# A change to a kernel

A Trainium2 kernel in raw Bass. Each change is traced through the code before it is run; then its result is given, and at the end why.

## The inputs

From the reference program:

~~~python
D_MODEL = 1024
BATCH = 1
SEQ = 128
DEPTH = 4
DEC_BATCH = 1
DEC_SEQ = 256
PAST_LEN = 128
GRID_W = 64
N_MIXERS = 3
N_GDN = (DEPTH + 2) // 3
N_GQA = (DEPTH + 1) // 3
N_MLA = DEPTH // 3
GDN_HEADS = 8
GDN_DK = 128
GDN_DV = 128
GDN_CONV = 5
GDN_CHUNK = 64
GDN_QKV = GDN_HEADS * (2 * GDN_DK + GDN_DV)
GDN_IN = GDN_QKV + GDN_HEADS * GDN_DV + 4 * GDN_HEADS
DT_MIN = 0.001
DT_MAX = 0.1
GQA_HEADS = 8
GQA_KV_HEADS = 2
GQA_GROUP = GQA_HEADS // GQA_KV_HEADS
GQA_HEAD_DIM = 128
GQA_IN = (GQA_HEADS + 2 * GQA_KV_HEADS) * GQA_HEAD_DIM
MLA_HEADS = 8
MLA_Q_LORA = 512
MLA_KV_LORA = 256
MLA_NOPE = 128
MLA_ROPE = 64
MLA_V = 128
MLA_IN = MLA_Q_LORA + MLA_KV_LORA + MLA_ROPE
N_EXPERTS = 16
N_GROUPS = 4
EXPERTS_PER_GROUP = N_EXPERTS // N_GROUPS
GROUP_SCORE_TOPK = 2
TOP_K = 2
D_EXPERT = 256
ROPE_THETA = 10000.0
Q_BLOCK = 128
ALPHA = (2 * DEPTH) ** 0.25
BETA_INIT = (8 * DEPTH) ** -0.25
NORM_EPS = 1e-6
kernel_name = "hybrid_flow_trunk_ctx_prefix_step"
~~~

The reference program's inputs, by name, type and shape:

~~~text
x_prompt: float32 [1, 128, 1024]
x_sample: float32 [1, 256, 1024]
state_gdn: float32 [1, 2, 2, 8, 128, 128]
cache_gqa_k: float32 [1, 1, 128, 2, 128]
cache_gqa_v: float32 [1, 1, 128, 2, 128]
cache_mla_ckv: float32 [1, 1, 128, 256]
cache_mla_krope: float32 [1, 1, 128, 64]
c: float32 [1, 1024]
c_ctx: float32 [1024]
w_ada: float32 [4, 1024, 6144]
b_ada: float32 [4, 6144]
ln_mix_g: float32 [4, 1024]
ln_mix_b: float32 [4, 1024]
ln_ffn_g: float32 [4, 1024]
ln_ffn_b: float32 [4, 1024]
gdn_w_in: float32 [2, 1024, 4128]
gdn_conv: float32 [2, 5, 3072]
gdn_a_log: float32 [2, 2, 8]
gdn_dt_bias: float32 [2, 2, 8]
gdn_norm_g: float32 [2, 128]
gdn_w_out: float32 [2, 1024, 1024]
gqa_w_in: float32 [1, 1024, 1536]
gqa_q_norm: float32 [1, 128]
gqa_k_norm: float32 [1, 128]
gqa_w_out: float32 [1, 1024, 1024]
mla_w_in: float32 [1, 1024, 832]
mla_q_norm: float32 [1, 512]
mla_kv_norm: float32 [1, 256]
mla_w_q_up: float32 [1, 512, 1536]
mla_w_kv_up: float32 [1, 256, 2048]
mla_w_out: float32 [1, 1024, 1024]
router_w: float32 [1024, 16]
router_b: float32 [16]
moe_w_gate: float32 [4, 16, 1024, 256]
moe_w_up: float32 [4, 16, 1024, 256]
moe_w_down: float32 [4, 16, 256, 1024]
~~~

## The kernel

This version passes the check below. Parts that the changes do not touch are left out, as marked.

~~~python
from collections import namedtuple
from contextlib import ExitStack
import numpy as np
import concourse.bass as bass
from concourse import mybir
F32 = mybir.dt.float32
F32R = mybir.dt.float32r
I32 = mybir.dt.int32
ALU = mybir.AluOpType
ACT = mybir.ActivationFunctionType
AX = mybir.AxisListType
P = 128
D = 1024
KT = D // P
CTX, LAT = 128, 256
T = CTX + LAT
# ... lines 17 to 26 left out
NE, NG, EPG = 16, 4, 4
# ... lines 28 to 35 left out
ADA_UNITS = 6 * D * KT // UNIT
EXPERT = 3 * KT * DE
# ... lines 38 to 44 left out
OUT_BANKS = (6, 7, 0, 1)
# ... lines 46 to 52 left out
MLA_UPS = {6 * _p - 1 + _turn: (_p + 1, _jobs) for _p in range(3)
           for _turn, _jobs in enumerate([(0,), (1,), (2,), (3, 4), (5, 6), (7,)])}
GQA_PIECES = {}
for _p in range(3):
    for _turn, (_t, _k0, _k1) in enumerate([(0, 0, 3), (0, 3, 6), (0, 6, 8), (1, 0, 4), (1, 4, 8)]):
        GQA_PIECES[6 * _p - 1 + _turn] = (6 + 2 * _p + _t, _k0, _k1)
# ... lines 59 to 67 left out
    "gqa": [UNIT] * 6 + OUT_UNITS,
    "mla": [UNIT] * 3 + [KT * P] + [3 * 4 * P, 2 * 4 * P] * 4 + OUT_UNITS,
# ... lines 70 to 77 stand in the diff
    if _x == 0:
        MOE_STEPS.append(("W", 0, 0))
    if _x in (4, 5):
# ... lines 81 to 96 stand in the diff
MOE_UNITS = [(j, e, part) for kind, j, e in MOE_STEPS if kind in "UD" for part in ((0, 1) if kind == "U" else (2,))]
PIECE = UNIT // 2
PIECES = EXPERT // PIECE
SPLITS = 3
MOE_FOLLOW, MOE_PIECE_OF = [("g", 0, m, None) for m in range(4)], {}
_open, _p = [], 0
for _kind, _j, _e in MOE_STEPS:
    if _kind in "UD":
        for _k in range(4 if _kind == "U" else 2):
            MOE_FOLLOW.append(("P", _j, _e, _p))
            MOE_PIECE_OF[_kind, _j, _e, _k] = _p
            _p += 1
            if _p == 1:
                MOE_FOLLOW.append(("r", 0, 0, None))
                MOE_FOLLOW += [("g", 0, _m, None) for _m in range(4, 8)]
# ... lines 112 to 117 stand in the diff
        _open.append((_kind.lower(), _j, _e, None))
    elif _e == EPG - 1:
        _open.append(("y", _j, _e, None))
# ... lines 121 to 126 stand in the diff
for _l in range(DEPTH - 1):
    if _l:
        ADA_PLAN.append((("mixer", _l), 6))
# ... lines 130 to 136 left out
def gdn_order(l):
    order = [("w", 0, 0), ("w", 0, 1)]
    for h in range(H):
        for half in range(2):
            if h + 1 < H:
                order.append(("w", h + 1, half))
# ... lines 143 to 147 left out
def unit_plan():
# ... lines 149 to 154 left out
    for l, kind in enumerate(KINDS):
# ... lines 156 to 164 left out
        stage(("moe", l), PARTS * NE)
# ... lines 166 to 184 left out
def const_table():
    c = np.zeros((P, CONST_COLS), np.float32)
    def put(name, a):
# ... lines 188 to 206 left out
    for n in (P, P // 2):
# ... lines 208 to 219 left out
        put(f"cos{n}", np.tile(np.cos(ang), (copies, 1)))
        put(f"sin{n}", np.tile(np.sin(ang), (copies, 1)))
# ... lines 222 to 239 left out
SCAN_STEPS = [(0, 0), (1, 0), (0, 1), (1, 1), (0, 2), (0, 3)]
def both_tile(t, half):
    return 3 - t if half and t else t
def scan_plan():
    plan = {}
    for r, (seg, k) in enumerate(SCAN_STEPS):
        base, size = ((CTX, LAT), (0, CTX))[seg]
        chunks = size // CHUNK
        before = SCAN_STEPS.index((seg, k - 1)) if k else None
        for d in range(2):
            c0 = base + CHUNK * (k if d == 0 else chunks - 1 - k)
            t, half = c0 // P, c0 % P // CHUNK
            plan[r, d] = Step(seg, t, half, c0, 2 * seg + d, k == 0, k == chunks - 1, before, both_tile(t, half))
# ... lines 253 to 286 left out
def trunk(nc, I, O):
    unit_at, n_units = unit_plan()
    with ExitStack() as ctx:
        def sb(name, shape, dt=F32):
            return ctx.enter_context(nc.sbuf_tensor(name, shape, dt))
        def sem(name):
            return ctx.enter_context(nc.semaphore(name))
        def sems(names):
# ... lines 295 to 301 stand in the diff
        ada_row = sb("ada_row", [P, P])
        mod = sb("mod", [P, DEPTH, 6 * KT, 2])
        lnt = sb("lnt", [P, 2, T])
        lnr = sb("lnr", [P, 8])
        x_gb = sb("x_gb", [P, 2, DEPTH * 2 * KT])
        h_gb = sb("h_gb", [P, 2, 2, KT, 2])
        flags = sb("flags", [P, NG, 3], I32)
        SCRATCH = 20700
        with nc.sbuf_tensor("bufo", [P, KT, T], F32) as bufo, nc.sbuf_tensor("scratch", [P, SCRATCH], F32) as scratch:
            pass
        ps = ctx.enter_context(nc.psum_tensor("ps", [P, 8, 512], F32))
# ... lines 313 to 392 left out
        m_qr = c(2, T)
        m_kn = c(4, NK)
# ... lines 395 to 400 stand in the diff
        e_pick = sb("e_pick", [P, TT, 2 * P], F32R)
        spare = bufh[:, :, :].rearrange("p k t -> p (k t)")
        e_sg, e_hid = (spare[:, o:o + 2 * DE].rearrange("p (b c) -> p b c", b=2) for o in (PIECE, PIECE + 2 * DE))
        e_hs = sb("e_hs", [P, 3, 2, KT, P], F32R)
        x_pick = e_hs[:, 2, 0, 0:TT, :]
        x_put = e_hs[:, 2, 1, 0:TT, :].rearrange("p a b -> p (a b)")
        x_yhi, x_ylo = (e_hs[:, 1, half, :, :].rearrange("p k c -> p (k c)") for half in range(2))
        e_whi, e_wlo = sb("e_whi", [P, SPLITS, PIECE], F32R), sb("e_wlo", [P, SPLITS, PIECE], F32R)
        e_cs = sb("e_cs", [P, 2, EPG])
        e_sidrow = lnt[:, 0, :]
        e_rs = sb("e_rs", [P, 2, TT * NE])
        rows = lnt[:, 1, :].rearrange("p (n e) -> p n e", n=8)
        e_rt = [rows[:, n, :] for n in range(8)] + [e_rs[:, n, :] for n in range(2)]
        e_sid = sb("e_sid", [P, 3, TT])
        e_cnt = sb("e_cnt", [P, NG])
# ... lines 416 to 424 left out
        chain_v, chain_a, chain_p = sems("chain_v chain_a chain_p")
# ... lines 426 to 449 left out
        F = moe_sems("f_")
        X = moe_sems("x_")
        x_w = sem("x_w")
        tiles_at, n_tiles = {}, 0
        for l, kind in enumerate(KINDS):
# ... lines 455 to 512 left out
        def _(sp):
# ... lines 514 to 522 left out
            for n, pair in enumerate(START_PAIRS):
                for x in range(2):
                    load(I["w_ada"][2 * pair + x], 2 * n + x)
                if n == 1:
                    sp.dma_start(bufx[:, :, :], I["x"]).then_inc(x_in, 16)
# ... lines 528 to 573 left out
            sp.dma_start(O["y"], bufx[:, :, :]).then_inc(y_out, 16)
# ... lines 575 to 578 left out
        def _(pe):
# ... lines 580 to 595 left out
            def project(l, stage, first, n, rhs, banks, wait_bank, tiles=None):
# ... lines 597 to 612 left out
            def out_part(l, t, k0, k1):
                u, banks = unit_at["out", l] + t // 2, OUT_BANKS
                if k0 == 0:
# ... lines 616 to 619 left out
                    if t >= len(banks):
                        pe.wait_ge(r_ready, KT * l + t - len(banks) + 1)
# ... lines 622 to 629 left out
            def layer_norm(n, rbuf, sqbuf, residual, stage=None):
                def column_sums(buf, ready):
                    for k in range(KT):
                        ready(k)
                        g = k % 4
                        last = mm(ps[32 * g:32 * g + 32, 5, 0:T], ones[:, 0:32], buf[:, k, :],
                                  start=(k < 4), stop=(k >= 4))
                    return last
                column_sums(rbuf, residual).then_inc(mean_mm, 1)
                pe.wait_ge(mean_taken, n + 1)
                mm(ps[:, 6, 0:T], C("fold"), lnt[:, 0, :], start=True, stop=True).then_inc(mean_all, 1)
                if stage:
                    ada_pair(*stage, 0)
                column_sums(sqbuf, lambda k: pe.wait_ge(squared, 4 * n + k // 2 + 1)).then_inc(var_mm, 1)
                pe.wait_ge(var_taken, n + 1)
                for t in range(TT):
                    last = mm(ps[:, 2, 2 * t:2 * t + 2], lnt[:, 1, P * t:P * t + P], C("fold")[:, 0:2],
                              start=True, stop=True)
                last.then_inc(var_tok, 1)
                pe.wait_ge(root_ready, n + 1)
                for t in range(TT):
                    last = mm(ps[:, 6, P * t:P * t + P], lnr[:, 4 + t:5 + t].to_broadcast([P, P]), ident,
                              start=True, stop=True)
                last.then_inc(root_all, 1)
                if stage:
                    ada_pair(*stage, 1)
# ... lines 656 to 894 left out
            def scan(l, h):
# ... lines 896 to 903 left out
                def ks(r):
                    for d in range(2):
                        s = SCAN[r, d]
                        if s.before is not None:
                            pe.wait_ge(s_done, hh * 10 + S_ORDER[s.before, d] + 1)
# ... lines 909 to 1196 left out
            def gather_piece(l, pair, m):
# ... lines 1198 to 1207 left out
                for f in range(2):
                    ft = 2 * q + f
# ... lines 1210 to 1222 left out
            def gather_block(n, comb_cols):
                pe.wait_ge(X["pick"], n + 1)
                for half, part in enumerate((e_hi, e_lo)):
                    for q in range(2):
                        if half:
                            pe.wait_ge(X["ga_ev"], n * 4 + q + 1)
                        for ft in range(4 * q, 4 * q + 4):
                            for t in range(TT):
                                last = mm(ps[:, 5 + q, P * (ft % 4):P * (ft % 4) + P],
                                          part[:, t, P * ft:P * ft + P], x_pick[:, t, :],
# ... lines 1233 to 1238 left out
            def transpose_hidden(S, n, b):
                pe.wait_ge(S["hid"], n + 1)
# ... lines 1241 to 1250 left out
            def down(S, n, p, e, k):
                b = p % SPLITS
                pe.wait_ge(S["whi"], n + 1)
                pe.wait_ge(S["wlo"], n + 1)
                for y in range(2):
                    cols = slice(512 * y, 512 * y + 512)
                    last = split_products(ps[:, 3 + y, :], [e_hidT[:, e % 2, part, k, :] for part in range(2)],
# ... lines 1258 to 1277 stand in the diff
                pe.wait_ge(S["wlo"], n + 1)
                for m in range(2):
                    kt, cols = 2 * k + m, slice(512 * m, 512 * m + 512)
                    last = split_products(ps[:, e % 2, :], [e_hs[:, j, part, kt, :] for part in range(2)],
                                          e_whi[:, b, cols], e_wlo[:, b, cols], kt == 0, kt == KT - 1,
# ... lines 1283 to 1294 stand in the diff
                            more = pe.value_load(flags[0:1, g, b:b + 1], min_val=0, max_val=1)
                            with pe.If(more > 0):
                                gather_block(n, lambda t: comb[:, t, bass.ds(g * EPG, EPG)])
                                pe.wait_ge(X["ga_ev"], n * 4 + 4)
                                for e in range(EPG):
                                    for k in range(PIECES):
                                        p = PIECES * e + k
                                        if k < 4:
                                            gate_up(X, n * (EPG * PIECES) + p, p, 0, e, k)
                                        else:
                                            if k == 4:
                                                transpose_hidden(X, n * EPG + e, e % 2)
                                                pe.wait_ge(X["thi"], n * EPG + (e + 1))
# ... lines 1308 to 1314 stand in the diff
                                pe.sem_inc(X["ga"], 5)
                                pe.sem_inc(X["tr"], EPG)
                                pe.sem_inc(X["wfree"], EPG * PIECES)
                                pe.sem_inc(X["sc"], KT)
                with pe.Else():
# ... lines 1320 to 1322 left out
                    pe.sem_inc(X["wfree"], BLOCKS * EPG * PIECES)
                    pe.sem_inc(X["sc"], BLOCKS * KT)
            def moe(l):
# ... lines 1326 to 1328 left out
                for kt in range(KT):
                    wait_h(pe, 2 * l + 1, kt)
                    g = kt % 4
                    last = mm(ps[32 * g:32 * g + 32, 4, 0:T], router_w[:, kt, :], bufh[:, kt, :],
# ... lines 1333 to 1336 left out
                def token_tile(n):
# ... lines 1338 to 1341 left out
                    for m in range(4):
                        last = nc.tensor.transpose(ps[:, TOKEN_BANKS[n % len(TOKEN_BANKS)], P * m:P * m + P],
                                                   bufh[:, 4 * half + m, P * t:P * t + P], ident)
# ... lines 1345 to 1347 left out
                for t in range(TT):
                    last = mm(ps[:, 2, NE * t:NE * t + NE], lnt[:, 1, P * t:P * t + P], C("fold_experts"),
# ... lines 1350 to 1383 left out
                for kind, j, e in MOE_STEPS:
                    n = NE * l + EPG * j + e
                    if kind == "G":
                        gather_piece(l, j, e)
                    elif kind == "W":
                        pair_weights(l, j, comb)
                    elif kind == "U":
                        if e == 0 and j % 2 == 0:
                            pe.wait_ge(F["ga_ev"], 16 * l + 8 * (j // 2) + 8)
                        for k in range(4):
                            p = MOE_PIECE_OF["U", j, e, k]
                            gate_up(F, MOE_PIECES * l + p, p, HS_OF[j], e, k)
                    elif kind == "T":
# ... lines 1397 to 1399 left out
                    elif kind == "D":
# ... lines 1401 to 1403 left out
                            pe.wait_ge(flags_ready, l + 1)
                            crowded = pe.value_load(flags[0:1, 0, 2:3], min_val=0, max_val=1)
# ... lines 1406 to 1416 stand in the diff
            pe.wait_ge(params_in, 16)
            pe.wait_ge(cond_ready, 1)
# ... lines 1419 to 1422 left out
            for l, kind in enumerate(KINDS):
                {"gdn": gdn, "gqa": gqa, "mla": mla}[kind](l)
# ... lines 1425 to 1431 stand in the diff
            op = nc.scalar.activation
            a = Chain(act, chain_a)
            def copy(out, in_, **kw):
                return op(out, in_, ACT.Copy, **kw)
            def modulated(n, k, src):
                for seg, cols in enumerate((CTXS, LATS)):
                    last = op(bufh[:, k, cols], src[:, k, cols], ACT.Identity, scale=h_gb[:, n % 2, 0, k, seg:seg + 1],
                              bias=h_gb[:, n % 2, 1, k, seg:seg + 1])
                last.then_inc(h_act, 1)
            def first_modulated(k0, k1):
                for k in range(k0, k1):
                    for seg, cols in enumerate((CTXS, LATS)):
                        last = op(bufh[:, k, cols], bufx[:, k, cols], ACT.Identity, scale=mrow(0, 1, k, seg),
                                  bias=mrow(0, 0, k, seg))
                    last.then_inc(h_act, 1)
            def layer_norm(n, rbuf, sqbuf, stage=None):
                op(lnr[:, 7:8], C("eps"), ACT.Sqrt)
                act.wait_ge(mean_mm, n + 1)
                copy(lnt[:, 0, :], ps[:, 5, 0:T]).then_inc(mean_taken, 1)
                for q in range(4):
                    act.wait_ge(centred, 4 * n + q + 1)
                    op(sqbuf[:, 2 * q:2 * q + 2, :], rbuf[:, 2 * q:2 * q + 2, :], ACT.Square).then_inc(squared, 1)
                act.wait_ge(var_mm, n + 1)
                copy(lnt[:, 1, :], ps[:, 5, 0:T]).then_inc(var_taken, 1)
                act.wait_ge(var_tok, n + 1)
                sums = ps[:, 2, 0:2 * TT].rearrange("p (t c) -> p t c", t=TT)
                op(lnr[:, 0:TT], sums[:, :, 0], ACT.Sqrt, bias=C("eps")).then_inc(dev_ready, 1)
                if n % 2 == 0:
                    op(lnr[:, 7:8], C("eps"), ACT.Sigmoid)
                act.wait_ge(gb_ready, n + 1)
                for k in range(H_ACT):
                    act.wait_ge(normed, KT * n + k + 1)
                    if n + 1 < 2 * DEPTH:
                        modulated(n + 1, k, bufo)
                    else:
                        op(bufx[:, k, :], bufo[:, k, :], ACT.Identity, scale=ln_g[:, n, k:k + 1],
                           bias=ln_b[:, n, k:k + 1]).then_inc(h_act, 1)
            def head_raw(l, n, m):
# ... lines 1470 to 1478 left out
                copy(g_cin[:, m, 4 + CTX:4 + T], ps[:, bank, LATS]).then_inc(raw_in, 1)
# ... lines 1480 to 1516 left out
            def v_copy(l, n):
                nn = li_of[l] * H + n
                act.wait_ge(v_tr, nn + 1)
                copy(g_vt2[:, n % 2, :, :].rearrange("p t c -> p (t c)"), ps[:, 4, 0:T]).then_inc(kv_tok, 1)
# ... lines 1521 to 1535 left out
            def gdn(l):
                li = li_of[l]
                act.wait_ge(ab_mm, 2 * li + 1)
                copy(lnt[:, 0, :], ps[:, 4, 0:T]).then_inc(ab_act, 1)
# ... lines 1540 to 1570 left out
            def taken(hh, job):
                dst, bank = INVERSE_COPY[job], INVERSE[job][2]
                act.wait_ge(inv_mm, hh * JOBS + INVERSE_AT[job] + 1)
                copy(g_inv[dst].rearrange("p d t c -> p (d t c)"), ps[:, bank, 0:T // 2]).then_inc(inv_cp, 1)
            def cross_taken(hh):
                act.wait_ge(inv_mm, hh * JOBS + INVERSE_AT[13] + 1)
                copy(g_crossed.rearrange("p t c -> p (t c)"), ps[:, INVERSE[13][2], 0:TT * 32]).then_inc(inv_cp, 1)
# ... lines 1578 to 1642 left out
            def sweep(l, scale_of, fill, joint):
# ... lines 1644 to 1650 left out
                def head_out(h):
                    act.wait_ge(pv_mm, a0 + TT * h + TT)
                    copy(bufo[:, h, :], ps[:, 4, 0:T]).then_inc(oh_ev, 1)
# ... lines 1654 to 1671 left out
            def gqa_taken(pos):
# ... lines 1673 to 1675 left out
                if t < H:
                    copy(q_qkv[:, t, :], ps[:, bank, 0:T], scale=R("gqa_q")).then_inc(raw_ev, 1)
                else:
                    copy(q_qkv[:, t, :], ps[:, bank, 0:T]).then_inc(raw_ev, 1)
# ... lines 1680 to 1685 left out
            def gqa(l):
# ... lines 1687 to 1693 left out
                for kv in range(2):
# ... lines 1695 to 1697 left out
                    copy(q_vall[:, kv, 2:4, :], src[:, 1:3, :]).then_inc(vt_ev, 1)
# ... lines 1699 to 1723 left out
            def mla(l):
                def taken(n, bank):
                    if n < 4:
                        copy(m_c[:, n, :], ps[:, bank, 0:T], scale=R("mla_q")[:, n:n + 1]).then_inc(raw_ev, 1)
                    else:
                        copy(m_c[:, n, :], ps[:, bank, 0:T]).then_inc(raw_ev, 1)
# ... lines 1730 to 1735 left out
                copy(m_kr, ps[:, 2, 0:T]).then_inc(raw_ev, 1)
# ... lines 1737 to 1759 left out
            def gathered_piece(l, pair, m):
                at = 16 * l + 8 * pair + m
                half, q = divmod(m, 4)
                act.wait_ge(F["ga"], at + 1)
                slots = e_hs[:, 0:2] if pair == 0 else e_hs[:, 0:3:2]
                copy(slots[:, :, half, 2 * q:2 * q + 2, :].rearrange("p g f c -> p g (f c)"),
                     ps[:, 5 + q % 2, :].rearrange("p (g c) -> p g c", g=2)).then_inc(F["ga_ev"], 1)
            def gathered_block(n):
                for half in range(2):
                    for q in range(2):
                        act.wait_ge(X["ga"], n * 5 + 2 * half + q + 1)
                        copy(e_hs[:, 0, half, 4 * q:4 * q + 4, :].rearrange("p k c -> p (k c)"),
                             ps[:, 5 + q, :]).then_inc(X["ga_ev"], 1)
            def split_high(S, n, p, w):
                act.wait_ge(S["wfree"], n + 1)
                copy(e_whi[:, p % SPLITS, :], w).then_inc(S["whi"], 1)
            def gate_silu(S, used_pieces, e):
                act.wait_ge(S["wfree"], used_pieces)
                op(e_sg[:, e % 2, :], ps[:, e % 2, 0:DE], ACT.Silu).then_inc(S["sg"], 1)
            def hidden_t(S, n, e):
                act.wait_ge(S["tr"], n + 1)
# ... lines 1781 to 1790 stand in the diff
                act.wait_ge(rt_mm, l + 1)
                op(e_rt[0], ps[:, 2, 0:TT * NE], ACT.Sigmoid).then_inc(score_ready, 1)
                for n in range(2 * TT):
                    half, t = n // TT, n % TT
                    act.wait_ge(tk_mm, 2 * TT * l + n + 1)
                    copy(e_hi[:, t, 512 * half:512 * half + 512], ps[:, TOKEN_BANKS[n % len(TOKEN_BANKS)], :])\
                        .then_inc(tk_hi, 1)
                u0 = unit_at["moe", l]
                for kind, j, e, p in MOE_FOLLOW:
                    n = NE * l + EPG * j + e
                    before = MOE_PIECES * l + SPLITS
                    if kind == "P":
# ... lines 1803 to 1805 left out
                        split_high(F, MOE_PIECES * l + p, p, unit(u)[:, PIECE * (p % 2):PIECE * (p % 2) + PIECE])
                    elif kind == "r":
                        act.wait_ge(row2_mm, l + 1)
                        copy(e_sidrow, ps[:, 7, P:P + T]).then_inc(row2_ready, 1)
                    elif kind == "g":
                        gathered_piece(l, j, e)
                    elif kind == "u":
                        gate_silu(F, before + MOE_PIECE_OF["U", j, e, 3] + 1, e)
# ... lines 1814 to 1825 stand in the diff
                            more = act.value_load(flags[0:1, g, b:b + 1], min_val=0, max_val=1)
                            with act.If(more > 0):
                                gathered_block(n)
                                for e in range(EPG):
                                    before = n * (EPG * PIECES) + SPLITS
                                    for k in range(PIECES):
                                        p = PIECES * e + k
                                        if k == 4:
                                            gate_silu(X, before + p, e)
                                            hidden_t(X, n * EPG + e, e)
                                        if p:
                                            act.wait_ge(X["wlo"], n * (EPG * PIECES) + p)
                                        src = I["moe"][g * EPG + (NE * l + e), :, k * PIECE:(k + 1) * PIECE]
# ... lines 1839 to 1845 stand in the diff
                                act.sem_inc(X["ga_ev"], 4)
                                act.sem_inc(X["whi"], EPG * PIECES)
                                act.sem_inc(X["sg"], EPG)
                                act.sem_inc(X["thi"], EPG)
# ... lines 1850 to 1856 stand in the diff
                    act.sem_inc(X["thi"], BLOCKS * EPG)
                    act.sem_inc(X["yhi"], 2 * BLOCKS)
                    act.sem_inc(x_w, BLOCKS * 16 * EPG * PIECES)
# ... lines 1860 to 1870 left out
            for l, kind in enumerate(KINDS):
                {"gdn": gdn, "gqa": gqa, "mla": mla}[kind](l)
                layer_norm(2 * l, bufh, bufo, ("mid", l) if l + 1 < DEPTH else None)
                moe(l)
                layer_norm(2 * l + 1, bufx, bufh, ("tail", l) if l + 1 < DEPTH else None)
        @block.vector
        def _(dve):
# ... lines 1878 to 1896 left out
            def first_modulated():
                for k in range(H_ACT, KT):
                    for seg, cols in enumerate((CTXS, LATS)):
                        last = ts_(bufh[:, k, cols], bufx[:, k, cols], mrow(0, 1, k, seg), mrow(0, 0, k, seg),
                                   ALU.mult, ALU.add)
                    last.then_inc(h_dve, 1)
            def residual(l, src, rbuf, ready):
                dve.wait_ge(ax_ready, 2 * l + 1)
                for k in range(KT):
                    ready(k)
                    for seg, cols in enumerate((CTXS, LATS)):
                        last = stt(rbuf[:, k, cols], src(k)[:, cols], mrow(l, 2, k, seg), bufx[:, k, cols],
                                   ALU.mult, ALU.add)
                    last.then_inc(r_ready, 1)
            def layer_norm(n, rbuf, stage=None):
                dve.wait_ge(mean_all, n + 1)
# ... lines 1913 to 1919 stand in the diff
                if stage:
                    stage_add(*stage, 0)
                dve.wait_ge(dev_ready, n + 1)
                V.reciprocal(lnr[:, 4:4 + TT], lnr[:, 0:TT]).then_inc(root_ready, 1)
                dve.wait_ge(centred, 4 * n + 4)
                dve.wait_ge(root_all, n + 1)
                for k in range(KT):
                    tt_(bufo[:, k, :], rbuf[:, k, :], ps[:, 6, 0:T], ALU.mult).then_inc(normed, 1)
                dve.wait_ge(gb_ready, n + 1)
                for k in range(H_ACT, KT):
                    dve.wait_ge(normed, KT * n + k + 1)
                    if n + 1 < 2 * DEPTH:
                        gb = h_gb[:, (n + 1) % 2, :, :, :]
                        for seg, cols in enumerate((CTXS, LATS)):
                            last = ts_(bufh[:, k, cols], bufo[:, k, cols], gb[:, 0, k, seg:seg + 1],
                                       gb[:, 1, k, seg:seg + 1], ALU.mult, ALU.add)
                    else:
                        last = ts_(bufx[:, k, :], bufo[:, k, :], ln_g[:, n, k:k + 1], ln_b[:, n, k:k + 1],
                                   ALU.mult, ALU.add)
                    last.then_inc(h_dve, 1)
                if stage:
                    stage_add(*stage, 1)
                    if stage[0] == "mid":
                        stage_add(*stage, 2, 3)
# ... lines 1944 to 2142 left out
            def scan(l, h):
# ... lines 2144 to 2152 left out
                def states(r):
                    for d in range(2):
# ... lines 2155 to 2162 left out
                        if s.before is not None:
                            dve.wait_ge(s_done, hh * 10 + S_ORDER[s.before, d] + 1)
# ... lines 2165 to 2222 left out
            def rotate(dst, x, bank, rows, cos, sin, before):
                if before:
                    dve.wait_ge(rot_done, before)
# ... lines 2226 to 2284 left out
            def route(l):
# ... lines 2286 to 2292 left out
                hi = t1[:, 0:24].rearrange("p (g a) -> p g a", a=2)
                lo = t2[:, 0:24].rearrange("p (g a) -> p g a", a=2)
# ... lines 2295 to 2383 left out
            def pick_block(column):
# ... lines 2385 to 2390 left out
                ts_(x_put, e_sidrow, C("block_slot")[:, bass.ds(column, 1)], None, ALU.is_equal)
            def put_back(j):
                ts_(e_put[:, j % 2, :], e_sidrow, C("block_slot")[:, j:j + 1], None, ALU.is_equal)
# ... lines 2394 to 2401 left out
            def hidden(S, n, j, e):
                dve.wait_ge(S["sg"], n + 1)
                b = e % 2
                stt(e_hid[:, b, :], ps[:, b, DE:2 * DE], e_cs[:, j, e:e + 1], e_sg[:, b, :],
                    ALU.mult, ALU.mult).then_inc(S["hid"], 1)
            def split_low(S, n, p, w):
                b = p % SPLITS
                dve.wait_ge(S["whi"], n + 1)
                return tt_(e_wlo[:, b, :], w, e_whi[:, b, :].bitcast(F32), ALU.subtract)
            def hidden_low(S, n, e):
                dve.wait_ge(S["thi"], n + 1)
# ... lines 2413 to 2423 stand in the diff
                    dve.wait_ge(S["sc"], n * KT + ft + 1)
                    for seg, cols in enumerate((CTXS, LATS)):
                        last = stt(bufx[:, ft, cols], ps[:, banks[ft % len(banks)], cols], mrow(l, 5, ft, seg),
# ... lines 2427 to 2436 stand in the diff
                    last_additions(l)
                    with dve.Fori(0, NG) as g:
                        v.enter(g, 4)
                        for b in range(2):
                            n = g * 2 + (2 * NG * l + b)
                            more = dve.value_load(flags[0:1, g, b:b + 1], min_val=0, max_val=1)
                            before = v.n
                            with dve.If(more > 0):
                                pick_block(g * 2 + (NG + b))
                                block_weights(n)
                                for e in range(EPG):
                                    for k in range(PIECES):
                                        if k == 4:
                                            hidden(X, n * EPG + e, 0, e)
# ... lines 2451 to 2457 stand in the diff
                                V.memset(e_cnt[:, 0:1], 0.0)
                            with dve.Else():
                                dve.sem_inc(chain_v, v.n - before)
                                dve.sem_inc(X["pick"], 1)
                                dve.sem_inc(X["wlo"], EPG * PIECES)
                                dve.sem_inc(X["tlo"], EPG)
                                dve.sem_inc(X["hid"], EPG)
                                dve.sem_inc(X["ylo"], 2)
                                dve.sem_inc(X["sc_ev"], KT)
                    v.leave(NG)
                with dve.Else():
# ... lines 2469 to 2471 left out
                    dve.sem_inc(X["wlo"], BLOCKS * EPG * PIECES)
                    dve.sem_inc(X["tlo"], BLOCKS * EPG)
                    dve.sem_inc(X["hid"], BLOCKS * EPG)
                    dve.sem_inc(X["ylo"], 2 * BLOCKS)
                    dve.sem_inc(X["sc_ev"], BLOCKS * KT)
                dve.wait_ge(X["sc_ev"], KT * BLOCKS * (l + 1))
            def moe(l):
                route(l)
                for kind, j, e, p in MOE_FOLLOW:
                    n = NE * l + EPG * j + e
                    if kind == "P":
# ... lines 2483 to 2488 stand in the diff
                            dve.wait_ge(row2_ready, l + 1)
                            dve.wait_ge(ax_ready, 2 * l + 2)
                            put_back(0)
                            put_back(1)
                            crowded_flags(l)
                    elif kind == "u":
                        hidden(F, n, j % 2, e)
# ... lines 2496 to 2508 stand in the diff
                last_group(l, crowded)
# ... lines 2510 to 2516 left out
            for l, kind in enumerate(KINDS):
# ... lines 2518 to 2526 left out
                layer_norm(2 * l, bufh, ("mid", l) if l + 1 < DEPTH else None)
                moe(l)
                layer_norm(2 * l + 1, bufx, ("tail", l) if l + 1 < DEPTH else None)
        @block.gpsimd
        def _(pool):
            G = nc.gpsimd
            p = Chain(pool, chain_p)
            def scale_residual(n):
                if n == 0:
                    wait_all_h(pool, 0)
                    for k in range(KT):
                        last = G.tensor_scalar(bufx[:, k, :], bufx[:, k, :], ALPHA, None, ALU.mult)
                    last.then_inc(ax_ready, 1)
                    return
                for k in range(KT):
                    pool.wait_ge(normed, KT * (n - 1) + k + 1)
                    last = G.tensor_scalar(bufx[:, k, :], bufo[:, k, :], x_gb[:, 0, KT * (n - 1) + k:KT * (n - 1) + k + 1],
# ... lines 2544 to 2726 left out
~~~

## The check

Each version is built for the chip and then run in the instruction-level simulator with its race detector on. The run must end, and the outputs must be finite and agree with the reference within bounds. A version can fail by a data race, a semaphore race, a deadlock, NaN or inf, wrong values, a read of memory that it has not written, or a refusal by the build. The simulator fills memory that was never written with NaN and refuses most reads of bytes that still belong to an earlier tile. The race detector takes semaphore waits and drains, with what follows from them, as order. Queue order serves between TensorE's matmuls and transposes, except in the row-tile case below; on another engine it does not order a compute instruction's write after an earlier compute instruction's read, whatever the distance. It also counts as data races, when nothing orders them, two engines on one PSUM bank and 32-partition quadrant, reads included; two matmuls from different row tiles of one tiling mode into one bank and quadrant; and two Pool instructions in which different Q7 cores both read or both write the same 16 partitions, the cores being counted from each operand's start partition. A wait on an engine's compute instruction covers its earlier compute instructions. Most reads of SBUF or PSUM bytes last written under another tensor's name are refused, padding included.

## Change 1, to the kernel above

~~~diff
--- before.py
+++ after.py
@@ -70,8 +70,6 @@
 }
 MOE_STEPS = []
 for _x in range(NE):
-    _group, _turn = divmod(_x - 6, EPG)
-    _late = _x >= 6 and _turn < 2
     if _x == 8:
         MOE_STEPS.append(("W", 1, 0))
     MOE_STEPS.append(("U", _x // EPG, _x % EPG))
@@ -81,16 +79,14 @@
         MOE_STEPS += [("G", 1, 4 * (_x - 4) + m) for m in range(2)]
     if _x == NE - 1:
         MOE_STEPS.append(("T", NG - 1, EPG - 2))
-    if _late:
-        MOE_STEPS.append(("S", _group, 2 * _turn))
+    if 10 <= _x < 14:
+        MOE_STEPS.append(("S", 1, _x - 10))
     if _x >= 2:
         MOE_STEPS.append(("D", (_x - 2) // EPG, (_x - 2) % EPG))
     if _x in (4, 5):
         MOE_STEPS += [("G", 1, 4 * (_x - 4) + m) for m in range(2, 4)]
     if _x == NE - 1:
-        MOE_STEPS.append(("T", NG - 1, EPG - 1))
-    if _late:
-        MOE_STEPS.append(("S", _group, 2 * _turn + 1))
+        MOE_STEPS += [("T", NG - 1, EPG - 1), ("A", NG - 1, 0)]
     if 1 <= _x < NE - 1:
         MOE_STEPS.append(("T", (_x - 1) // EPG, (_x - 1) % EPG))
 MOE_STEPS += [("D", 3, 2), ("D", 3, 3)] + [("S", 3, q) for q in range(4)]
@@ -112,6 +108,8 @@
             if _k == 1:
                 MOE_FOLLOW += _open
                 _open = []
+    if _kind == "A":
+        continue
     if _kind == "W":
         _open.insert(0, ("w", _j, _e, None))
     elif _kind != "D":
@@ -121,6 +119,8 @@
 MOE_FOLLOW += _open
 MOE_PIECES = _p
 HS_OF = [0, 1, 0, 2]
+LAST_BANKS = (6, 7, 0, 1, 2)
+EARLY_ROWS = 4
 ADA_PAIRS = DEPTH * ADA_UNITS // 2
 HEAD_PAIRS = (2, 2, 2, 2, 2, 1, 1, 2)
 ADA_PLAN = [(("start", 0), 4), (("head", 0), sum(HEAD_PAIRS))]
@@ -295,7 +295,9 @@
             return [sem(n) for n in names.split()]
         ring = sb("ring", [P, RING, UNIT])
         bufx = sb("bufx", [P, KT, T])
-        bufh = sb("bufh", [P, KT, T])
+        with nc.sbuf_tensor("bufh", [P, KT, T], F32) as bufh:
+            pass
+        bufh_r = sb("bufh_r", [P, KT, T], F32R).rearrange("p k t -> p (k t)")
         con = sb("con", [P, CONST_COLS])
         par = sb("par", [P, PARAM_COLS])
         silc = sb("silc", [P, KT, 32])
@@ -395,6 +397,7 @@
         m_v = c(2, NK // P, 2 * P)
         m_root = c(TT)
         e_yhi, e_ylo = sb("e_yhi", [P, D], F32R), sb("e_ylo", [P, D], F32R)
+        y_parts = [(e_yhi, e_ylo), (bufh_r[:, 0:D], bufh_r[:, 2 * D:3 * D])]
         e_put = sb("e_put", [P, 2, T], F32R)
         e_hidT = sb("e_hidT", [P, 2, 2, 2, P], F32R)
         e_hi, e_lo = sb("e_hi", [P, TT, D], F32R), sb("e_lo", [P, TT, D], F32R)
@@ -1258,20 +1261,40 @@
                                           e_whi[:, b, cols], e_wlo[:, b, cols],
                                           e == 0 and k == 0, e == EPG - 1 and k == 1, S is F and p % 2 == 1 and y == 0)
                 last.then_inc(S["wfree"], 1)
-            def scatter_piece(S, n, q, put, banks, first_of_two):
+            def scatter_block(n, q):
                 for ft in (2 * q, 2 * q + 1):
                     if ft % 4 == 0:
-                        pe.wait_ge(S["yhi"], 2 * n + ft // 4 + 1)
-                        pe.wait_ge(S["ylo"], 2 * n + ft // 4 + 1)
-                    if ft >= len(banks):
-                        pe.wait_ge(S["sc_ev"], n * KT + (ft - len(banks) + 1))
-                    elif first_of_two is not None:
-                        pe.wait_ge(S["sc_ev"], first_of_two)
-                    b = banks[ft % len(banks)]
-                    hi, lo = (e_yhi, e_ylo) if S is F else (x_yhi, x_ylo)
-                    mm(ps[:, b, 0:T], hi[:, P * ft:P * ft + P], put, start=True, stop=False)
-                    mm(ps[:, b, 0:T], lo[:, P * ft:P * ft + P], put,
-                       start=False, stop=True).then_inc(S["sc"], 1)
+                        pe.wait_ge(X["yhi"], 2 * n + ft // 4 + 1)
+                        pe.wait_ge(X["ylo"], 2 * n + ft // 4 + 1)
+                    if ft >= 2:
+                        pe.wait_ge(X["sc_ev"], n * KT + (ft - 2 + 1))
+                    b = (5, 6)[ft % 2]
+                    mm(ps[:, b, 0:T], x_yhi[:, P * ft:P * ft + P], x_put, start=True, stop=False)
+                    mm(ps[:, b, 0:T], x_ylo[:, P * ft:P * ft + P], x_put,
+                       start=False, stop=True).then_inc(X["sc"], 1)
+            def group_rows(l, j, ft, b):
+                for part in range(2):
+                    last = mm(ps[:, b, 0:T], y_parts[j % 2][part][:, P * ft:P * ft + P], e_put[:, j % 2, :],
+                              start=(j % 2 == 0 and part == 0), stop=(j % 2 == 1 and part == 1))
+                return last
+            def scatter_pair(l, j, ft, banks, begun):
+                n, b = 2 * l + j // 2, banks[ft % len(banks)]
+                if ft >= len(banks):
+                    pe.wait_ge(F["sc_ev"], n * KT + (ft - len(banks) + 1))
+                elif n:
+                    pe.wait_ge(F["sc_ev"], n * KT)
+                if not begun:
+                    group_rows(l, j - 1, ft, b)
+                if ft % 4 == 0:
+                    pe.wait_ge(F["yhi"], 2 * (NG * l + j) + ft // 4 + 1)
+                    pe.wait_ge(F["ylo"], 2 * (NG * l + j) + ft // 4 + 1)
+                group_rows(l, j, ft, b).then_inc(F["sc"], 1)
+            def third_group_rows(l):
+                pe.wait_ge(F["yhi"], 2 * (NG * l + NG - 1))
+                pe.wait_ge(F["ylo"], 2 * (NG * l + NG - 1))
+                pe.wait_ge(F["sc_ev"], KT * (2 * l + 1))
+                for ft in range(EARLY_ROWS):
+                    group_rows(l, NG - 2, ft, LAST_BANKS[ft])
             def gate_up(S, n, p, j, e, k):
                 b = p % SPLITS
                 pe.wait_ge(S["whi"], n + 1)
@@ -1283,12 +1306,12 @@
                                           S is F and p % 2 == 1 and m == 0)
                 last.then_inc(S["wfree"], 1)
             def last_scatter(l):
-                for q in range(4):
-                    scatter_piece(F, NG * l + NG - 1, q, e_put[:, (NG - 1) % 2, :], (6, 0, 1, 2), (NG * l + NG - 1) * KT)
+                for ft in range(KT):
+                    scatter_pair(l, NG - 1, ft, LAST_BANKS, ft < EARLY_ROWS)
             def last_group(l, comb, crowded):
                 with pe.If(crowded > 0):
                     last_scatter(l)
-                    pe.wait_ge(F["sc_ev"], KT * NG * (l + 1))
+                    pe.wait_ge(F["sc_ev"], KT * 2 * (l + 1))
                     with pe.Fori(0, NG) as g:
                         for b in range(2):
                             n = g * 2 + (2 * NG * l + b)
@@ -1308,7 +1331,7 @@
                                                 pe.wait_ge(X["tlo"], n * EPG + (e + 1))
                                             down(X, n * (EPG * PIECES) + p, p, e, k - 4)
                                 for q in range(4):
-                                    scatter_piece(X, n, q, x_put, (5, 6), None)
+                                    scatter_block(n, q)
                                 pe.wait_ge(X["sc_ev"], n * KT + KT)
                                 pe.nop()
                             with pe.Else():
@@ -1406,11 +1429,15 @@
                         for k in range(2):
                             p = MOE_PIECE_OF["D", j, e, k]
                             down(F, MOE_PIECES * l + p, p, e, k)
-                    elif j < NG - 1:
-                        n = NG * l + j
+                    elif kind == "A":
+                        third_group_rows(l)
+                    elif j == 1:
                         if e == 0:
                             pe.wait_ge(F["ga_ev"], 16 * l + 16)
-                        scatter_piece(F, n, e, e_put[:, j % 2, :], (5, 6), n * KT if n else None)
+                            pe.wait_ge(F["yhi"], 2 * (NG * l + 1))
+                            pe.wait_ge(F["ylo"], 2 * (NG * l + 1))
+                        for ft in (2 * e, 2 * e + 1):
+                            scatter_pair(l, 1, ft, (5, 6), False)
                 last_group(l, comb, crowded)
             for S in (F, X):
                 pe.sem_inc(S["wfree"], SPLITS)
@@ -1425,7 +1452,7 @@
                 layer_norm(2 * l, bufh, bufo, lambda k: pe.wait_ge(r_ready, KT * l + k + 1),
                            ("mid", l) if l + 1 < DEPTH else None)
                 moe(l)
-                layer_norm(2 * l + 1, bufx, bufh, lambda k: pe.wait_ge(F["sc_ev"], KT * (NG * l + NG - 1) + k + 1),
+                layer_norm(2 * l + 1, bufx, bufh, lambda k: pe.wait_ge(F["sc_ev"], KT * (2 * l + 1) + k + 1),
                            ("tail", l) if l + 1 < DEPTH else None)
         @block.scalar
         def _(act):
@@ -1781,10 +1808,10 @@
                 b = e % 2
                 copy(e_hidT[:, b, 0, :, :].rearrange("p f c -> p (f c)"),
                      ps[:, 2, 256 * b:256 * b + 256]).then_inc(S["thi"], 1)
-            def y_high(S, used_pieces):
+            def y_high(S, used_pieces, hi):
                 act.wait_ge(S["wfree"], used_pieces)
                 for y in range(2):
-                    copy((e_yhi if S is F else x_yhi)[:, 512 * y:512 * y + 512], ps[:, 3 + y, :]).then_inc(S["yhi"], 1)
+                    copy(hi[:, 512 * y:512 * y + 512], ps[:, 3 + y, :]).then_inc(S["yhi"], 1)
             def moe(l):
                 act.wait_ge(rt_part, l + 1)
                 copy(lnt[:, 1, :], ps[:, 4, 0:T]).then_inc(rt_taken, 1)
@@ -1814,12 +1841,12 @@
                     elif kind == "t":
                         hidden_t(F, n, e)
                     elif kind == "y" and j < NG - 1:
-                        y_high(F, before + MOE_PIECE_OF["D", j, e, 1] + 1)
+                        y_high(F, before + MOE_PIECE_OF["D", j, e, 1] + 1, y_parts[j % 2][0])
                     if kind == "t" and (j, e) == (NG - 1, EPG - 1):
                         act.wait_ge(flags_ready, l + 1)
                         crowded = act.value_load(flags[0:1, 0, 2:3], min_val=0, max_val=1)
                 with act.If(crowded > 0):
-                    y_high(F, MOE_PIECES * (l + 1) + SPLITS)
+                    y_high(F, MOE_PIECES * (l + 1) + SPLITS, y_parts[1][0])
                     with act.Fori(0, NG) as g:
                         for b in range(2):
                             n = g * 2 + (2 * NG * l + b)
@@ -1839,7 +1866,7 @@
                                         act.dma_start(spare[:, 0:PIECE], src).then_inc(x_w, 16)
                                         act.wait_ge(x_w, (n * (EPG * PIECES) + (p + 1)) * 16)
                                         split_high(X, n * (EPG * PIECES) + p, p, spare[:, 0:PIECE])
-                                y_high(X, n * (EPG * PIECES) + (SPLITS + EPG * PIECES))
+                                y_high(X, n * (EPG * PIECES) + (SPLITS + EPG * PIECES), x_yhi)
                                 act.wait_ge(X["sc_ev"], n * KT + KT)
                                 copy(e_sg[:, 0, 0:1], C("eps"))
                             with act.Else():
@@ -1850,7 +1877,7 @@
                                 act.sem_inc(X["yhi"], 2)
                                 act.sem_inc(x_w, 16 * EPG * PIECES)
                 with act.Else():
-                    y_high(F, MOE_PIECES * (l + 1) + SPLITS)
+                    y_high(F, MOE_PIECES * (l + 1) + SPLITS, y_parts[1][0])
                     act.sem_inc(X["ga_ev"], BLOCKS * 4)
                     act.sem_inc(X["whi"], BLOCKS * EPG * PIECES)
                     act.sem_inc(X["sg"], BLOCKS * EPG)
@@ -1913,7 +1940,7 @@
                 if n % 2 == 0:
                     dve.wait_ge(r_ready, KT * (n // 2 + 1))
                 else:
-                    dve.wait_ge(F["sc_ev"], KT * NG * (n // 2 + 1))
+                    dve.wait_ge(F["sc_ev"], KT * 2 * (n // 2 + 1))
                 for q in range(4):
                     tiles = rbuf[:, 2 * q:2 * q + 2, :]
                     tt_(tiles, tiles, spread(ps[:, 6, 0:T], 2), ALU.subtract).then_inc(centred, 1)
@@ -2413,11 +2440,10 @@
                 b = e % 2
                 tt_(e_hidT[:, b, 1, :, :], ps[:, 2, 256 * b:256 * b + 256].rearrange("p (f c) -> p f c", f=2),
                     e_hidT[:, b, 0, :, :].bitcast(F32), ALU.subtract).then_inc(S["tlo"], 1)
-            def y_low(S, n):
+            def y_low(S, n, hi, lo):
                 for y in range(2):
                     dve.wait_ge(S["yhi"], 2 * n + y + 1)
                     cols = slice(512 * y, 512 * y + 512)
-                    hi, lo = (e_yhi, e_ylo) if S is F else (x_yhi, x_ylo)
                     tt_(lo[:, cols], ps[:, 3 + y, :], hi[:, cols].bitcast(F32), ALU.subtract).then_inc(S["ylo"], 1)
             def scattered(S, l, n, q, banks):
                 for ft in (2 * q, 2 * q + 1):
@@ -2427,10 +2453,10 @@
                                    bufx[:, ft, cols], ALU.mult, ALU.add)
                     last.then_inc(S["sc_ev"], 1)
             def last_additions(l):
-                y_low(F, NG * l + NG - 1)
-                dve.wait_ge(F["sc_ev"], KT * (NG * l + NG - 1))
+                y_low(F, NG * l + NG - 1, *y_parts[1])
+                dve.wait_ge(F["sc_ev"], KT * (2 * l + 1))
                 for q in range(4):
-                    scattered(F, l, NG * l + NG - 1, q, (6, 0, 1, 2))
+                    scattered(F, l, 2 * l + 1, q, LAST_BANKS)
             def last_group(l, crowded):
                 before_all = (v.base, v.n)
                 with dve.If(crowded > 0):
@@ -2451,7 +2477,7 @@
                                             hidden_low(X, n * EPG + e, e)
                                         p = PIECES * e + k
                                         split_low(X, n * (EPG * PIECES) + p, p, spare[:, 0:PIECE]).then_inc(X["wlo"], 1)
-                                y_low(X, n)
+                                y_low(X, n, x_yhi, x_ylo)
                                 for q in range(4):
                                     scattered(X, l, n, q, (5, 6))
                                 dve.wait_ge(X["sc_ev"], n * KT + KT)
@@ -2483,6 +2509,8 @@
                         w = unit(unit_at["moe", l] + p // 2)[:, PIECE * (p % 2):PIECE * (p % 2) + PIECE]
                         split_low(F, MOE_PIECES * l + p, p, w).then_inc(F["wlo"], 1)
                     elif kind == "w":
+                        if j:
+                            dve.wait_ge(F["hid"], NE * l + 2 * EPG)
                         pair_weights(l, j)
                         if j == 0:
                             pick_pair(1)
@@ -2496,13 +2524,14 @@
                     elif kind == "t":
                         hidden_low(F, n, e)
                     elif kind == "y" and j < NG - 1:
-                        y_low(F, NG * l + j)
-                    elif kind == "s" and j < NG - 1:
-                        if e == 0 and l + j:
-                            dve.wait_ge(F["sc_ev"], KT * (NG * l + j))
-                        scattered(F, l, NG * l + j, e, (5, 6))
-                        if e == 3 and j < 2:
-                            put_back(j + 2)
+                        y_low(F, NG * l + j, *y_parts[j % 2])
+                    elif kind == "s" and j == 1:
+                        if e == 0 and l:
+                            dve.wait_ge(F["sc_ev"], KT * 2 * l)
+                        scattered(F, l, 2 * l, e, (5, 6))
+                        if e == 3:
+                            put_back(2)
+                            put_back(3)
                     if kind == "t" and (j, e) == (NG - 1, EPG - 1):
                         dve.wait_ge(flags_ready, l + 1)
                         crowded = dve.value_load(flags[0:1, 0, 2:3], min_val=0, max_val=1)
~~~

### Trace

1. Hunks in order.
- MOE_STEPS: S steps for groups 0, 1 and 2 at turns x=6 to 15 become four S(1,q) steps at x=10 to 13. A(3,0) follows T(3,3). MOE_FOLLOW skips A.
- LAST_BANKS (6,7,0,1,2) and EARLY_ROWS=4 are new.
- `bufh` is freed and `bufh_r` (F32R, same size) takes its bytes. `y_parts[1]` is its columns 0:1024 and 2048:3072.
- PE: `scatter_block` (X only), `group_rows`, `scatter_pair`, `third_group_rows`. F["sc"] and F["sc_ev"] now count 2*KT per layer.
- `last_scatter`, `last_group`, and the S and A branches; the residual wait of `layer_norm`.
- ACT: `y_high` takes its destination.
- DVE: layer norm threshold, `y_low` operands, `last_additions`, a new wait on F["hid"], the s branch and `put_back(2)`, `put_back(3)`.

2. Aliasing. `spare` is 3072 columns and PIECE is 1024, from the two 512-column slices in `gate_up`. `e_sg` and `e_hid` take 1024:1536 and 1536:2048. Does `y_parts[1]` meet them? Its halves are 0:1024 and 2048:3072, so no. Each half is written by `copy(hi[...])` or `tt_(lo[...])` and read through the same `bufh_r` view. There is no cross-name read. Total space is unchanged, because one 12288-byte row replaces the other. F32R views feed `mm` against F32R `e_put`, and `.bitcast(F32)` is on an AP slice.

3. Does y_high(1) overwrite `bufh` while PE still needs it? The router and token transposes precede MOE_STEPS on PE. `y_high` waits F["wfree"] past D(1,3), and the Trainium skill's TensorE page has matmuls complete in program order. PE also waited for the producers of `bufh`. DVE writes lo only after F["yhi"]. This closes.
 After the MoE, ACT squares into `bufh` only after `centred`. DVE gives that after sc_ev reaches KT*2*(l+1), and sc_ev follows every F["sc"]. The square rewrites all eight tiles under `bufh`.

4. Crowded path. DMA writes `spare[:, 0:PIECE]` over group 3's hi half. Can PE or DVE still read it? The DMA follows `gathered_block`, which waits X["ga"]. PE raises that after `last_scatter` and its wait for KT*2*(l+1). DVE's `y_low` read is covered by the same sc_ev. Closed. `scatter_block` keeps X's old banks, counts and sources.

5. Step order by hand. x=9: U(2,1), D(1,3), T(2,0). x=10: U(2,2), S(1,0), D(2,0), T(2,1). x=13: U(3,1), S(1,3), D(2,3), T(3,0). x=15: U(3,3), T(3,2), D(3,1), T(3,3), A, then D(3,2), D(3,3), S(3,*).
 In MOE_FOLLOW y(1) is opened after D(1,3) and emitted after piece 1 of U(2,2). PE needs it at S(1,0), after all of U(2,2). No cycle. s(1,0) is emitted after piece 1 of D(2,0), and PE wants its sc_ev values only at S(1,1): ft=2 needs 16l+1, ft=3 needs 16l+2. No cycle.

6. Removed waits: S(0,*) stood near D(1,0), which overwrites banks 3 and 4. Does anything still order y_low(0) before D(1,0)? y(0) opens at D(0,3) in x=5 and t(1,0) opens later in the same turn, so DVE runs y_low(0) before hidden_low(1,0). The D branch's own waits are left out, but the X path waits "thi" and "tlo" before `down`, and reading e_hidT requires them. Such a tlo wait covers the earlier y_low. The pairs y(1)/t(2,0) and y(2)/t(3,0) have the same order.

7. Lifetime of `y_parts[0]`. It holds group 0 until S(1,3), then group 2. y_high(2) waits wfree after D(2,3), and PE issues S(1,3) before D(2,3), so the reads are over. DVE's read of group 0's hi is ordered through PE's wait `F["ylo"], 2 * (NG * l + 1)`. Group 3 goes to `y_parts[1]`, so group 2 survives for ft=4..7 in `last_scatter`. y_high(3) waits all pieces, past S(1,*), where PE waited group 1's ylo through 2*(4l+1)+2.

8. `e_put`. put_back(2) and put_back(3) overwrite both slots. They follow `scattered` for q=3, which waits F["sc"] 16l+8; that increment is on the last matmul reading either slot. Does PE see the new masks? s(1,3) is emitted during D(2,3), before y(2). `third_group_rows` waits ylo 2*(4l+3), group 2's second increment, so both masks are covered. The first masks come at w(0), before y(0), and S(1,0) waits group 0's ylo.

9. PSUM for S(1,*): banks 5 and 6. Gathers for pair 1 end at x=5, and ga_ev 16l+16 is awaited. At l=0, n=0 needs no previous scatter; later layers wait n*KT=16l.
 PSUM for A: banks 6, 7, 0, 1.
- Bank 6: `sc_ev` 16l+8 closes it.
- Banks 0 and 1: U(3,2) and U(3,3) used them; T(3,3) waits F["hid"] for its own expert, and DVE's `hidden` waited `sg`. Both readers are done.
- Bank 7: ACT's row copy precedes w(0)'s `row2_ready` wait. If pair weights use bank 7 too (lines left out), w(1) precedes u(2,0) on DVE, hence the awaited hid.
 D(3,2) and D(3,3) use banks 3 and 4 only, so the open sums are untouched.

10. Accumulation flags. For pair (2,3): group 2 hi has start=True, lo continues, group 3 hi continues, lo has stop=True. No second start hits that bank before the read. ft=4 takes bank 2 after D(3,3), whose operand needs bank 2's hi and lo evacuated. ft=5,6,7 return to banks 6,7,0 after sc_ev 16l+9,+10,+11. DVE uses the same `banks[ft % len(banks)]`. One increment per ft gives F["sc"] 16l+16 at layer end, matching `n = 2 * l + j // 2`.

11. DVE same-engine hazards. w(1) rewrites weights that `hidden` read. The new wait needs hid 16l+8; u(1,3) is flushed at piece 1 of D(1,1) in x=7, before w(1). It is reachable and orders the write after the reads. For `bufx`, the second addition waits 8*(2l+1), the first in later layers waits 16l, and w(0)'s `ax_ready` covers the scaling. y_low operands `*y_parts[1]` agree with ACT in both branches.

12. Next users. PE's column sums wait 8*(2l+1)+k+1 up to 16l+16, so `ada_pair` and later users of bank 7 come after DVE's reads. Other F["sc_ev"] thresholds could sit in left-out lines; nothing printed shows one.

13. Weighing. No printed line yields a race, cycle or wrong sum. The riskiest access is `third_group_rows` writing banks 7, 0 and 1 early. It is closed by the `hid` wait in `transpose_hidden` at T(3,3), with `sc_ev` 8*(2l+1) for bank 6. The reuse of `bufh` is closed by `wfree` and `centred`. The remaining doubt lies in left-out lines. The forecast is a pass.

Verdict before the run: it passes the check (chance of passing: 83 in 100).

### Result

The version passed the check. It also gave the right result on a Trainium2 chip.

## Why change 1 passed

A near version failed with a data race:

~~~text
RaceCondition: Single-core race (core 0)
WRITE(e_cs) without proper synchronization with prior op READ(e_cs) which is DVE instruction #717, but this WRITE is only synchronized with DVE instructions through #716.
Prior Instruction I-26909 : DVE TensorScalarPtr wait:S[f_sg]>=8 out=[dt.float32@bufh_set+1792:[[3072, 128], [1, 256]]] in=[dt.float32@ps_set+768:[[4096, 128], [1, 256]], dt.float32@e_cs_set+7:[[8, 128], [1, 1]], dt.float32@bufh_set+1280:[[3072, 128], [1, 256]]] op0=AluOpType.mult reverse0=False op1=AluOpType.mult reverse1=False apply_transpose=False is_tensor_scalar_addr=False is_scalar_tensor_tensor=True is_tensor_tensor_scan=False negate_second_output=False  update:S[f_hid]++1
[cut]
~~~

From that version to this one:

~~~diff
--- before.py
+++ after.py
@@ -2510,4 +2510,6 @@
                         split_low(F, MOE_PIECES * l + p, p, w).then_inc(F["wlo"], 1)
                     elif kind == "w":
+                        if j:
+                            dve.wait_ge(F["hid"], NE * l + 2 * EPG)
                         pair_weights(l, j)
                         if j == 0:
~~~

The most fragile spot is DVE's `pair_weights(l, 1)`, which rewrites `e_cs` while `hidden` for group 1, expert 3 may still read it. The near version's message names that reader and a write of `e_cs`; the one added wait, placed before `pair_weights`, points to that call as the writer. The reader waits `S[f_sg]>=8`, takes `e_cs_set+7` (j=1, e=3) and makes the eighth `f_hid` increment. The write was ordered only through #716, and the reader is #717.

The versions differ in one wait, `dve.wait_ge(F["hid"], NE * l + 2 * EPG)`. At l=0 it needs 8, which is that increment. The deciding rule is the check's own: outside TensorE, queue order does not order a compute instruction's write after an earlier compute instruction's read. The wait cannot hang, since u(1,3) is emitted at piece 1 of D(1,1), before w(1).

The earlier kernel most likely had this order indirectly. PE issued S(0,3) before W. Its ft=6 waited for the `sc_ev` of ft=4, which DVE raised in s(0,2), after u(1,3). If DVE's `pair_weights` waits for PE's matmul (its body is left out), the read was covered. The change removes the S(0,*) steps, and that path with them.

Elsewhere, `put_back(2)` and `put_back(3)` rewrite `e_put` only after `F["sc"]` reaches 16l+8. `y_parts[1]` keeps clear of columns 1024 to 2047, where `e_sg` and `e_hid` lie.

The trace in hindsight. Step 11 decided it: it ties the new wait at 16l+8 to `hidden`'s reads of the weights and shows that the wait is reachable. The near version's message confirms the reader and the buffer. Step 6 asked what the removed S(0,*) steps had ordered, but only for banks 3 and 4, not for `e_cs`. Step 13 ranked `third_group_rows` as the riskiest access, while the near run broke at `e_cs`. Steps 6, 9 and 12 leaned partly on left-out lines (D's waits, bank 7 in pair weights, other `sc_ev` thresholds). The pass settles these for the check, and the chip gave the right result too.

To carry over. When scatter steps with their semaphore waits are moved or removed, list each same-engine rewrite of a small shared buffer such as `e_cs`, and find a wait that covers its last reader, including orders that ran indirectly through another engine.
